# A change to a kernel

A Trainium2 kernel in raw Bass. Each change is traced through the code before it is run; then its result is given, and at the end why.

## The inputs

From the reference program:

~~~python
D_MODEL = 1024
BATCH = 1
SEQ = 512
DEPTH = 2
HEAD_DIM = 64
FOX_HEADS = 6
DIFF_HEADS = 4
DIFF_QK_DIM = 32
DIFF_V_DIM = 64
DSA_HEADS = 6
DSA_KV_DIM = 64
IDX_HEADS = 4
IDX_DIM = 64
DSA_TOPK = 256
ROPE_THETA = 500000.0
ROPE_FRACTION = 4
Q_BLOCK = 128
NORM_EPS = 1e-6
FFN_HIDDEN = -(-8 * D_MODEL // (3 * 256)) * 256
MIX_WIDTH = FOX_HEADS * HEAD_DIM + DIFF_HEADS * DIFF_V_DIM + DSA_HEADS * HEAD_DIM
SPLIT_SIZES = (
    FOX_HEADS * HEAD_DIM,
    FOX_HEADS * HEAD_DIM,
    FOX_HEADS * HEAD_DIM,
    FOX_HEADS,
    DIFF_HEADS * 2 * DIFF_QK_DIM,
    DIFF_HEADS * 2 * DIFF_QK_DIM,
    DIFF_HEADS * DIFF_V_DIM,
    DSA_HEADS * HEAD_DIM,
    DSA_KV_DIM,
    DSA_KV_DIM,
    IDX_HEADS * IDX_DIM,
    IDX_DIM,
    IDX_HEADS,
)
IN_WIDTH = sum(SPLIT_SIZES)
GRID_W = 64
CTX_LEN = 256
ROPE_THETA_2 = 10000.0
A_HEADS = 8
A_KV_HEADS = 2
A_WINDOW = 128
A_BLOCK = 128
B_HEADS = 8
B_Q_LORA = 384
B_KV_LORA = 256
B_NOPE = 64
B_ROPE = 32
B_V = 64
B_BLOCK = 128
def setup_inputs(seed=0):
    out = dict(first_inputs(seed))
    for name, value in second_inputs(seed + 1).items():
        if name != "x":
            out[name + "_2"] = value
    return out
def setup_inputs(seed=0):
    import zlib
    import numpy as np
    out = dict(_drawn_inputs(seed))
    spreads = {}
    factors = {'attn_norm': 4.018,
     'fox_qn': 8.0,
     'fox_kn': 8.0,
     'diff_qn': 8.0,
     'diff_kn': 8.0,
     'diff_lk1': 4.837,
     'diff_lq2': 2.741,
     'diff_subln': 8.0,
     'dsa_qn': 8.0,
     'dsa_kn': 8.0,
     'ffn_norm': 4.813,
     'ctx_2': 3.185,
     'ada_b_2': 8.0,
     'norm_g_2': 8.0,
     'a_sink_2': 8.0,
     'b_q_norm_g_2': 8.0,
     'b_w_uq_2': 5.306,
     'b_kv_norm_g_2': 8.0,
     'c_rpb_2': 8.0}
    for name, (base, spread) in spreads.items():
        noise = np.random.default_rng([zlib.crc32(name.encode()), seed]).standard_normal(out[name].shape)
        drawn = base * np.exp(spread * noise) if base else spread * noise
        out[name] = __import__('jax').numpy.asarray(drawn.astype(out[name].dtype))
    for name, factor in factors.items():
        out[name] = (out[name] * factor).astype(out[name].dtype)
    return out
~~~

## The kernel

This version passes the check below. Parts that the changes do not touch are left out, as marked.

~~~python
from contextlib import ExitStack
import numpy as np
import concourse.bass as bass
from concourse import mybir
F32 = mybir.dt.float32
F32R = mybir.dt.float32r
ALU = mybir.AluOpType
ACT = mybir.ActivationFunctionType
AX = mybir.AxisListType
ds = bass.ds
P = 128
DM = 1024
KD = DM // P
S = 512
# ... lines 15 to 96 left out
class Base(dict):
    def add(self, counts, times=1):
        for k, v in counts.items():
            self[k] = self[k] + v * times
# ... lines 101 to 114 left out
def build_program(nc, I, consts, out):
    ctx = ExitStack()
    with ctx:
# ... lines 118 to 150 left out
        R = X0 + KD * S * 4
# ... lines 152 to 193 left out
        square_sum = at("square_sum", [P, S], F32, R + 126976)
# ... lines 195 to 261 left out
        sig = Signals()
        sig.x_loaded = semaphore("x_loaded")
        sig.x_half0 = semaphore("x_half0")
        sig.x_half1 = semaphore("x_half1")
        sig.consts = semaphore("consts")
        sig.pad_done = semaphore("pad_done")
        sig.pad_store = semaphore("pad_store")
        sig.out_stored = semaphore("out_stored")
        sig.w_high_done = semaphore("w_high_done")
        sig.w_low_done = semaphore("w_low_done")
        sig.w_used = semaphore("w_used")
        sig.bank_done = semaphore("bank_done")
        sig.evac_act = semaphore("evac_act")
        sig.evac_vec = semaphore("evac_vec")
        sig.sq_ready = semaphore("sq_ready")
        sig.sq_added = semaphore("sq_added")
        sig.ctx_copied = semaphore("ctx_copied")
        sig.gate_scaled = semaphore("gate_scaled")
        sig.silu_scaled = semaphore("silu_scaled")
        sig.sum_step = semaphore("sum_step")
        sig.root_ready = semaphore("root_ready")
        sig.inv_ready = semaphore("inv_ready")
        sig.full_ready = semaphore("full_ready")
        sig.part_high = semaphore("part_high")
        sig.part_low = semaphore("part_low")
        sig.ctx_part = semaphore("ctx_part")
        sig.staged_ready = semaphore("staged_ready")
        sig.qk_bank = semaphore("qk_bank")
        sig.qk_ready = semaphore("qk_ready")
        sig.scores_ready = semaphore("scores_ready")
        sig.max_ready = semaphore("max_ready")
        sig.probs_ready = semaphore("probs_ready")
        sig.probs_turned = semaphore("probs_turned")
        sig.turned_ready = semaphore("turned_ready")
        sig.turned_second = semaphore("turned_second")
        sig.sum_inverse = semaphore("sum_inverse")
        sig.o_ready = semaphore("o_ready")
        sig.o_done = semaphore("o_done")
        sig.prep_act = semaphore("prep_act")
        sig.prep_vec = semaphore("prep_vec")
        sig.prep_inverse = semaphore("prep_inverse")
        sig.prep_pool = semaphore("prep_pool")
        sig.prep_pe = semaphore("prep_pe")
        sig.z_store0 = semaphore("z_store0")
        sig.z_store1 = semaphore("z_store1")
        sig.z_load0 = semaphore("z_load0")
        sig.silu_ready = semaphore("silu_ready")
        sig.prod_ready = semaphore("prod_ready")
        sig.bias_load0 = semaphore("bias_load0")
        sig.bias_load1 = semaphore("bias_load1")
        sig.bias_masked = semaphore("bias_masked")
        sig.pool_prep = semaphore("pool_prep")
        sig.mod_ready = semaphore("mod_ready")
        sig.side_landed = semaphore("side_landed")
        sig.ada_landed0 = semaphore("ada_landed0")
        sig.ada_landed1 = semaphore("ada_landed1")
        sig.ada_half = semaphore("ada_half")
        sig.ada_added = semaphore("ada_added")
        sig.ada_done = semaphore("ada_done")
        sig.ada_taken = semaphore("ada_taken")
        sig.cond_ready = semaphore("cond_ready")
        sig.x_turned = semaphore("x_turned")
        sig.x_copied = semaphore("x_copied")
        sig.idx_staged = semaphore("idx_staged")
        sig.idx_turned = semaphore("idx_turned")
        sig.idx_copied = semaphore("idx_copied")
        sig.idx_scores = semaphore("idx_scores")
        sig.idx_relu = semaphore("idx_relu")
        sig.idx_used = semaphore("idx_used")
        sig.combined = semaphore("combined")
        sig.inverse_wide = semaphore("inverse_wide")
        sig.wide_ready = semaphore("wide_ready")
        sig.o_scaled = semaphore("o_scaled")
        sig.fold_ready = semaphore("fold_ready")
        sig.fold_taken = semaphore("fold_taken")
        sig.pair_squared = semaphore("pair_squared")
        sig.pair_summed = semaphore("pair_summed")
        sig.pair_rooted = semaphore("pair_rooted")
        sig.pair_inverse = semaphore("pair_inverse")
        sig.pair_wide = semaphore("pair_wide")
        sig.pair_done = semaphore("pair_done")
        sig.keep_ready = semaphore("keep_ready")
        sig.half_scored = semaphore("half_scored")
        sig.sink_ready = semaphore("sink_ready")
        sig.sink_exp = semaphore("sink_exp")
        sig.rope_staged = semaphore("rope_staged")
        sig.keys_staged = semaphore("keys_staged")
        sig.pair_staged = semaphore("pair_staged")
# ... lines 350 to 500 left out
        class Modulation:
# ... lines 502 to 509 left out
            def multiply(self, e, B, g, half, ch):
# ... lines 511 to 513 left out
                for k in range(4 * half, 4 * half + 4):
                    ch.wait(e)
                    for v in range(2):
# ... lines 517 to 519 left out
                        else:
                            ins = e.scalar_tensor_tensor(out=acc, in0=w, scalar=c, in1=acc, op0=ALU.mult, op1=ALU.add)
# ... lines 522 to 535 left out
            def take(self, e, B, L, g):
# ... lines 537 to 539 left out
                e.tensor_tensor(mod[:].rearrange("p l k v -> p (l k) v")[:, at:at + self.SHARE, :],
                                ps[:, 7, 0:2 * self.SHARE].rearrange("p (k v) -> p k v", v=2),
                                cols[:, VEC_AT["ada_b_2"] + at:VEC_AT["ada_b_2"] + at + self.SHARE].unsqueeze(2).to_broadcast([P, self.SHARE, 2]),
                                ALU.add).then_inc(sig.ada_taken, 1)
# ... lines 544 to 621 left out
        class AddOut(Evac):
# ... lines 623 to 628 left out
            def vector(self, e, B, L, st, i, ch):
                follow, last = Base(B), self.follow and i == st.groups - 1
                follow.add(st.counts)
                for n, m, t0, nt in st.order():
# ... lines 633 to 635 left out
                    if self.gate is None:
                        e.tensor_tensor(x, ps[:, bank, 0:nt], x, ALU.add).then_inc(sig.evac_vec, 1)
                    else:
                        g = mod[:, self.gate, 16 + k, (0 if t0 == 0 else 1):(1 if t0 == 0 else 2)]
                        e.scalar_tensor_tensor(out=x, in0=ps[:, bank, 0:nt], scalar=g, in1=x, op0=ALU.mult, op1=ALU.add).then_inc(sig.evac_vec, 1)
# ... lines 641 to 677 left out
        class GateUp(Product):
# ... lines 679 to 688 left out
            def sync(self, e, B, L, ch):
                for b, i, odd in self.each(B):
# ... lines 691 to 693 left out
                    if i == 0:
                        e.wait_ge(sig.sq_ready, B["sq_ready"])
# ... lines 696 to 718 left out
            def gpsimd(self, e, B, L, ch):
                for b, i, odd in self.each(B):
                    self.evac.gpsimd(e, b, L, self, i, ch)
# ... lines 722 to 764 left out
            def gpsimd(self, e, B, L, st, i, ch):
                for m in range(2):
                    e.wait_ge(sig.silu_ready, B["silu_ready"] + m + 1)
                    e.tensor_tensor(gated[:, m, :], gated[:, m, :], inv_wide[:], ALU.mult).then_inc(sig.silu_scaled, 1)
# ... lines 769 to 776 left out
                    self.need(e, B, st, 2 + m)
                    e.tensor_tensor(gated[:, m, :], ps[:, st.bank(i, 2 + m), :], gated[:, m, :], ALU.mult).then_inc(sig.prod_ready, 1)
                for m in range(2):
                    e.wait_ge(sig.part_high, B["part_high"] + m + 1)
                    e.tensor_tensor(act_lo[:, i * 2 + m, :], gated[:, m, :], act_hi[:, i * 2 + m, :].bitcast(F32),
                                    ALU.subtract).then_inc(sig.part_low, 1)
        class WideProduct(Product):
            def __init__(self, src, kts, hi, lo, evac, paced=0):
                self.mode, self.src, self.kts, self.hi, self.lo, self.evac = "feat", src, kts, hi, lo, evac
                self.tiles, self.spill, self.tokens, self.width, self.all_banks = KD, False, S, DM, KD
                self.paced = paced
                self.pieces, self.next_size, self.groups, self.first_bank = len(kts), 2048, 1, 0
                self.counts = {"piece": self.pieces, "pair": self.pieces // 2, "w_high_done": self.pieces,
                               "w_low_done": self.pieces, "w_used": self.pieces, "bank_done": KD - 1}
                self.counts.update(evac.counts(self))
                self.per = self.counts
                self.first_size = kts[0] * DM
                assert self.pieces % 2 == 0
            def sync(self, e, B, L, ch):
                k = 0
                for j, nk in enumerate(self.kts):
                    load_piece(e, B, j, self.src(L, k, nk), nk, DM)
                    k = k + nk
            def all_cuts(self, e, B, cut):
                for j in range(1, self.pieces):
                    cut(e, B, j, self.kts[j] * DM)
                if self.next_size:
                    cut(e, B, self.pieces, self.next_size)
            def scalar(self, e, B, L, ch):
                self.all_cuts(e, B, cut_high)
            def vector(self, e, B, L, ch):
                self.all_cuts(e, B, cut_low)
                self.evac.vector(e, B, L, self, 0, ch)
            def tensor(self, e, B, L, ch):
                k = 0
                for j, nk in enumerate(self.kts):
                    need_piece(e, B, j)
                    wh = w_high[j % 2][:, 0:nk * DM].rearrange("p (k c) -> p k c", k=nk)
                    wl = w_low[j % 2][:, 0:nk * DM].rearrange("p (k c) -> p k c", k=nk)
                    first, last = j == 0, j == self.pieces - 1
                    for m in range(KD):
                        bank = self.bank(0, m)
                        if first:
                            claim(e, bank)
                        for kk in range(nk):
                            if self.paced and m == 0:
                                e.wait_ge(sig.part_low, B["part_low"] - self.paced + k + kk + 1)
                            mm = three(e, ps[:, bank, :], wh[:, kk, m * P:(m + 1) * P], wl[:, kk, m * P:(m + 1) * P],
                                       self.hi[:, k + kk, :], self.lo[:, k + kk, :], "w", first and kk == 0, last and kk == nk - 1)
                        if last:
                            release(bank, B, self.evac.taken(self, m))
                            if m < KD - 1:
                                mm.then_inc(sig.bank_done, 1)
                    mm.then_inc(sig.w_used, 1)
                    k = k + nk
        class Gained(Stage):
            chase = True
            late = ("sq_ready", "sq_added", "part_high", "part_low")
            def __init__(self, L, name, squares_, size, opens=False):
                self.opens = opens
                self.gain = lambda k: cols[:, VEC_AT[name] + L * KD + k:VEC_AT[name] + L * KD + k + 1]
                self.squares_, self.size = squares_, size
                self.counts = {"part_high": KD, "part_low": KD, "sq_ready": KD, "sq_added": KD - 1}
            def scalar(self, e, B, L, ch):
                def square(k):
                    if k >= 3:
                        e.wait_ge(sig.sq_added, B["sq_added"] + k - 2)
                    dst = square_sum[:] if k == 0 else self.squares_[:, k % 2, :]
                    e.activation(dst, x_t[:, k, :], ACT.Square).then_inc(sig.sq_ready, 1)
                for k in range(KD):
                    e.wait_ge(sig.evac_vec, B["evac_vec"] - KD + k + 1)
                    e.activation(h1_hi[:, k, :], x_t[:, k, :], ACT.Copy, scale=self.gain(k)).then_inc(sig.part_high, 1)
                    if k < KD - 2:
                        square(k)
                    if self.opens and k == 3:
                        cut_high(e, B, 0, self.size)
                cut_high(e, B, 1, self.size)
                square(KD - 2)
                square(KD - 1)
            def cut_chunk(self, e, B, k):
# ... lines 857 to 870 stand in the diff
                for t in range(NT):
                    mm = e.matmul(ps[:, 7, t:t + 1], square_sum[:, t * P:(t + 1) * P], ones[:, 0:1], start=True, stop=True)
                mm.then_inc(sig.sum_step, 1)
            def sum_wide(self, e, B):
                claim(e, 7)
                e.wait_ge(sig.sq_added, B["sq_added"])
                e.matmul(ps[:, 7, :], ones[:], square_sum[:], start=True, stop=True).then_inc(sig.sum_step, 1)
                release(7, B, ("root_ready", 1))
            def root(self, e, B, dst, src):
                e.wait_ge(sig.sum_step, B["sum_step"] + 1)
                e.activation(dst, src, ACT.Sqrt, scale=1.0 / DM, bias=eps_col[:, 0:1]).then_inc(sig.root_ready, 1)
            def root_rows(self, e, B):
                self.root(e, B, inv_rows[:], ps[:, 7, 0:NT])
            def root_wide(self, e, B):
                self.root(e, B, inv_wide[:], ps[:, 7, :])
            def invert(self, e, B, t):
                e.wait_ge(sig.root_ready, B["root_ready"] + 1)
                e.reciprocal(t, t).then_inc(sig.inv_ready, 1)
                e.wait_ge(sig.inv_ready, B["inv_ready"] + 1)
            def invert_rows(self, e, B):
                self.invert(e, B, inv_rows[:])
            def invert_wide(self, e, B):
                self.invert(e, B, inv_wide[:])
        class Norm(Stage):
            def __init__(self, ns, chunks, spans, hi, lo, groups=(KD,), chase=False):
                self.chase = chase
                self.ns, self.chunks, self.spans, self.hi, self.lo, self.groups = ns, chunks, spans, hi, lo, groups
                self.group_of = [g for g, n in enumerate(groups) for _ in range(n)]
                c, s = len(chunks), len(spans)
                self.counts = {"sq_ready": c, "sum_step": c, "root_ready": 1, "inv_ready": 1, "full_ready": c,
                               "part_high": c, "part_low": c}
            def scalar(self, e, B, L, ch):
                ns = self.ns
                for n, k in enumerate(self.chunks):
                    if n >= 2:
                        e.wait_ge(sig.sum_step, B["sum_step"] + n - 1)
                    if self.chase:
                        e.wait_ge(sig.evac_vec, B["evac_vec"] - KD + n + 1)
                    for si, (src, nt, t0, gain, shift) in enumerate(self.spans):
                        ins = e.activation(ns.sq[:, n % 2, t0:t0 + nt], src[:, k, :] if src.shape[1] > 1 else src[:, 0, :], ACT.Square)
                    ins.then_inc(sig.sq_ready, 1)
                e.wait_ge(sig.sum_step, B["sum_step"] + len(self.chunks))
                for g, size in enumerate(self.groups):
                    for si, (src, nt, t0, gain, shift) in enumerate(self.spans):
                        ins = e.activation(ns.root[:, g, t0:t0 + nt], ps[:, 2 * g + si, 0:nt], ACT.Sqrt, scale=1.0 / (size * P),
                                           bias=eps_col[:, 0:1])
                ins.then_inc(sig.root_ready, 1)
                T = sum(s[1] for s in self.spans)
                for n, k in enumerate(self.chunks):
                    e.wait_ge(sig.full_ready, B["full_ready"] + n + 1)
                    e.activation(self.hi[:, n, 0:T], ns.full[:, n % 2, 0:T], ACT.Copy).then_inc(sig.part_high, 1)
            def tensor(self, e, B, L, ch):
                for n, g in enumerate(self.group_of):
                    e.wait_ge(sig.sq_ready, B["sq_ready"] + n + 1)
                    first, last = g not in self.group_of[:n], g not in self.group_of[n + 1:]
                    for si, (src, nt, t0, gain, shift) in enumerate(self.spans):
                        mm = e.matmul(ps[:, 2 * g + si, 0:nt], ones[:], self.ns.sq[:, n % 2, t0:t0 + nt], start=first, stop=last)
                    mm.then_inc(sig.sum_step, 1)
            def vector(self, e, B, L, ch):
                ns = self.ns
                T = sum(s[1] for s in self.spans)
                e.wait_ge(sig.root_ready, B["root_ready"] + 1)
                G = len(self.groups)
                e.reciprocal(ns.inv[:, 0:G, 0:T], ns.root[:, 0:G, 0:T]).then_inc(sig.inv_ready, 1)
                e.wait_ge(sig.inv_ready, B["inv_ready"] + 1)
                def full(n):
                    k = self.chunks[n]
                    if n >= 2:
                        e.wait_ge(sig.part_low, B["part_low"] + n - 1)
                    for src, nt, t0, gain, shift in self.spans:
                        ins = e.scalar_tensor_tensor(out=ns.full[:, n % 2, t0:t0 + nt], in0=src[:, k, :], scalar=gain(L, k),
                                                     in1=ns.inv[:, self.group_of[n], t0:t0 + nt], op0=ALU.mult, op1=ALU.mult)
                        if shift:
                            ch.step(ins)
                    if self.spans[0][4]:
                        ch.wait(e)
                        for src, nt, t0, gain, shift in self.spans:
                            ins = e.tensor_scalar(ns.full[:, n % 2, t0:t0 + nt], ns.full[:, n % 2, t0:t0 + nt],
                                                  shift(L, k), None, ALU.add)
                    ins.then_inc(sig.full_ready, 1)
# ... lines 951 to 977 left out
        class WidePairs(Stage):
# ... lines 979 to 1195 left out
            def vector(self, e, B, L, ch):
                def maxima(s):
# ... lines 1198 to 1216 left out
                    for m in range(2):
# ... lines 1218 to 1221 left out
                        ch.step(e.tensor_tensor_reduce(a, a, bias, 1.0, seed2[:, c], ALU.add, ALU.max, max2[:, c]))
                        ch.wait(e)
                        e.tensor_scalar(neg_max2[:, c], max2[:, c], -1.0, None, ALU.mult).then_inc(sig.max_ready, 1)
                def sink_in(u):
# ... lines 1226 to 1228 left out
                    e.tensor_tensor(view(sink_part), view(neg_max2), bc(sink[:, x.head:x.head + 2].unsqueeze(1), [P, len(x.tiles), 2]),
                                    ALU.add).then_inc(sig.sink_ready, 1)
                def invert(u):
                    a, b = 2 * self.first[u], 2 * self.final[u] + 2
                    e.wait_ge(sig.probs_ready, B["probs_ready"] + self.final[u] + 1)
                    if self.units[u].kind == "window":
                        e.wait_ge(sig.sink_exp, B["sink_exp"] + u + 1)
                        ch.step(e.tensor_tensor(sums2[:, a:b], sums2[:, a:b], sink_part[:, a:b], ALU.add))
# ... lines 1237 to 1258 left out
                        w, i = (y.rearrange("p (r c) -> p r c", c=64) for y in (w, i))
                    e.tensor_tensor(w, i, z, ALU.mult).then_inc(sig.wide_ready, 1)
                if not self.grid:
                    for kv in range(2):
                        key = qkv_a[:, :, 512 + 64 * kv:576 + 64 * kv]
                        e.tensor_copy(key_stage[kv][:].rearrange("p t (c w) -> p t c w", c=2),
                                      bc(key.unsqueeze(2), [P, NA, 2, 64])).then_inc(sig.keys_staged, 1)
                for s in range(-1, self.N + 1):
                    if s - 1 in self.ends:
                        gate_wide(self.ends[s - 1])
                    if s in self.ends:
                        invert(self.ends[s])
                    if s + 1 < self.N:
                        maxima(s + 1)
                    if s + 1 in self.ends and self.units[self.ends[s + 1]].kind == "window":
                        sink_in(self.ends[s + 1])
                    if 0 <= s < self.N:
                        copy_probs(s)
            def gpsimd(self, e, B, L, ch):
                if not self.grid:
                    e.tensor_copy(kvx[:, :, :, 128:160], bc(k_rope.unsqueeze(2), [P, NA, BH, 32])).then_inc(sig.rope_staged, 1)
                else:
                    e.wait_ge(sig.bias_load1, B["bias_load1"] + 64)
                    mask_bias(e, 1)
                for u, x in enumerate(self.units):
                    e.wait_ge(sig.wide_ready, B["wide_ready"] + u + 1)
                    e.wait_ge(sig.o_done, B["o_done"] + u + 1)
                    e.tensor_tensor(self.o_all[:, x.chunk, x.t0:x.t0 + x.cols], o_raw2[:, 0:x.cols], wide2[:, 0:x.cols], ALU.mult).then_inc(sig.o_scaled, 1)
                    p = u + 2
                    if self.grid and p < self.U:
                        name = f"bias_load{p % 2}"
                        e.wait_ge(sems[name], B[name] + 64 * (p // 2 + p % 2))
                        mask_bias(e, p)
        def mask_bias(e, p):
            b = bias2[p % 2][:, :, 1:15, :]
            cm = con[:, CONST_AT["colmask"][0]:CONST_AT["colmask"][1]].unsqueeze(1).unsqueeze(1).to_broadcast([P, 2, 14, 64])
            e.tensor_tensor(b, b, cm, ALU.add).then_inc(sig.bias_masked, 1)
        class BiasAhead(Stage):
            counts = {"bias_load0": 64, "bias_masked": 1}
            aside = True
            def scalar(self, e, B, L, ch):
                for m in range(2):
                    for half in range(2):
                        e.dma_start(bias2[0][64 * half:64 * half + 64, m, 1:15, :], bias_source(m, half)).then_inc(sig.bias_load0, 16)
            def gpsimd(self, e, B, L, ch):
                e.wait_ge(sig.bias_load0, B["bias_load0"] + 64)
                mask_bias(e, 0)
        VEC_ROWS = [("attn_norm", 16), ("ffn_norm", 16), ("norm_g_2", 16), ("final_g_2", 8), ("b_q_norm_g_2", 3),
                    ("b_kv_norm_g_2", 2), ("c_2", 8), ("c_ctx_2", 8), ("ada_b_2", 48)]
        VEC_AT, n = {}, 0
        for name, w in VEC_ROWS:
            VEC_AT[name] = n
            n += w
        FIRST, LOADS = 3 + len(VEC_ROWS), 1 + len(ROWS) + 1
        class Start(Stage):
            counts = {"x_loaded": 16 * FIRST, "x_half0": 16, "x_half1": 16, "consts": 16 * LOADS, "x_turned": 9, "x_copied": 1,
                      "cond_ready": 2, "pool_prep": 2, "pad_store": 16, "pad_done": 16, "w_high_done": 1, "w_low_done": 1, "evac_vec": KD,
                      "prep_vec": 1}
            late = tuple(counts)
            def __init__(self, follow):
                self.follow = follow
            def sync(self, e, B, L, ch):
                first = layers[0][1]
                for half in range(2):
                    src = I["x"][0][:, 512 * half:512 * half + 512].rearrange("(t p) d -> p t d", p=P)
                    e.dma_start(x_rows[:, 0:NT, 512 * half:512 * half + 512], src).then_inc(sems[f"x_half{half}"], 16)
                    first.load(e, B, 0, 0, half)
                e.dma_start(con[:, P:], consts[:, P:]).then_inc(sig.consts, 16)
                for name, w in ROWS:
                    lo, hi = ROW_AT[name]
                    src = bass.AP(I[name].tensor, 0, [[0, P], [w, DEPTH], [1, w]])
                    e.dma_start(rows[:, :, lo:hi], src).then_inc(sig.consts, 16)
                e.dma_start(sink[:], bass.AP(I["a_sink_2"].tensor, 0, [[0, P], [1, 8]])).then_inc(sig.consts, 16)
            def gpsimd(self, e, B, L, ch):
                e.memset(pad_rows[:], 0.0).then_inc(sig.pool_prep, 1)
                e.memset(ones[:], 1.0).then_inc(sig.pool_prep, 1)
                e.wait_ge(sig.pool_prep, B["pool_prep"] + 2)
                e.dma_start(pad_rows[:, 0:15, 48:79], I["c_rpb_2"][0]).then_inc(sig.pad_done, 16)
                e.wait_ge(sig.pad_done, B["pad_done"] + 16)
                e.dma_start(pad_dram, pad_rows[:]).then_inc(sig.pad_store, 16)
# ... lines 1339 to 1344 stand in the diff
                    if k % 4 == 0:
                        e.wait_ge(sems[f"x_half{k // 4}"], B[f"x_half{k // 4}"] + 16)
                    if k == 7:
                        e.wait_ge(sig.x_copied, B["x_copied"] + 1)
                    for t in range(NT):
                        mm = e.transpose(ps[:, bank, t * P:(t + 1) * P], x_rows[:, t, k * P:(k + 1) * P], ident)
                    mm.then_inc(sig.x_turned, 1)
                    release(bank, B, ("evac_vec", k + 1))
            def vector(self, e, B, L, ch):
                follow = Base(B)
                follow.add(self.counts)
                e.memset(eps_col[:], EPS).then_inc(sig.prep_vec, 1)
                e.wait_ge(sig.x_turned, B["x_turned"] + 1)
                e.tensor_copy(cols[:], ps[:, 0, 0:127]).then_inc(sig.x_copied, 1)
                for k in range(KD):
                    e.wait_ge(sig.x_turned, B["x_turned"] + k + 2)
                    e.tensor_copy(x_t[:, k, :], ps[:, (k + 1) % 8, :]).then_inc(sig.evac_vec, 1)
                    if k:
                        self.follow.cut_chunk(e, follow, k - 1)
                    if k == 4:
                        cut_low(e, B, 0, 2048)
# ... lines 1366 to 1371 stand in the diff
                ch.step(e.tensor_tensor(sub_col[:], cols[:, 125:127], cst("sub_scale"), ALU.mult))
                ch.step(e.tensor_copy(ident_r[:], ident))
                ch.step(e.tensor_copy(band_r[:, 0:P], cst("before")))
                ch.step(e.tensor_copy(band_r[:, P:3 * P], cst("causal")[:, 256:512]))
            def scalar(self, e, B, L, ch):
                e.dma_start(con[:, 0:P], consts[:, 0:P]).then_inc(sig.x_loaded, 16)
                for name, w in VEC_ROWS:
                    src = I[name]
                    flat = src.rearrange("a b -> (a b)") if len(src.shape) == 2 else src
                    e.dma_start(vecs[VEC_AT[name]:VEC_AT[name] + w, :], flat.rearrange("(k p) -> k p", p=P)).then_inc(sig.x_loaded, 16)
                for half in range(2):
                    e.dma_start(vecs[125:127, 64 * half:64 * half + 64], I["diff_subln"]).then_inc(sig.x_loaded, 16)
                e.wait_ge(sig.x_copied, B["x_copied"] + 1)
                for v, name in enumerate(("c_2", "c_ctx_2")):
                    a = VEC_AT[name]
                    e.activation(cond[:, :, v], cols[:, a:a + 8], ACT.Silu).then_inc(sig.cond_ready, 1)
        def bc(a, shape):
            return a.to_broadcast(shape)
        def rotate(e, ch, x1, x2, c, s, tmps):
            a, b, c2, d = tmps
            ch.wait(e)
            ch.step(e.tensor_tensor(a, x1, c, ALU.mult))
            ch.step(e.tensor_tensor(b, x2, s, ALU.mult))
            ch.step(e.tensor_tensor(c2, x2, c, ALU.mult))
            ch.step(e.tensor_tensor(d, x1, s, ALU.mult))
            ch.wait(e)
            ch.step(e.tensor_tensor(x1, a, b, ALU.subtract))
            return e.tensor_tensor(x2, c2, d, ALU.add)
        NORMS = [(FQ, 12, 64, 0), (DQ, 16, 32, 12), (SQ_, 7, 64, 28)]
        SQ_AT = {FQ: 0, DQ: 768, SQ_: 1280}
        class Heads(Stage):
            counts = {"prep_act": 6, "prep_vec": 4, "prep_pe": 1, "prep_inverse": 1, "prep_pool": 1}
            def scalar(self, e, B, L, ch):
                for c, h, w, _ in NORMS:
                    e.activation(squares[:, :, SQ_AT[c]:SQ_AT[c] + h * w], proj[:, :, c:c + h * w], ACT.Square).then_inc(sig.prep_act, 1)
                e.wait_ge(sig.prep_vec, B["prep_vec"] + 1)
                ch.step(e.activation(lam[:, 2:4], lam[:, 0:2], ACT.Exp))
                ch.step(e.activation(small[:, 468:492], small[:, 444:468], ACT.Exp, scale=-1.0))
                ch.wait(e)
                e.activation(small[:, 492:516], small[:, 468:492], ACT.Ln, bias=ones[:, 0:1]).then_inc(sig.prep_act, 1)
                e.wait_ge(sig.prep_vec, B["prep_vec"] + 2)
                ss, rt = (small[:, a:a + 140].rearrange("p (t g) -> p t g", t=NT) for a in (0, 140))
                for c, h, w, g in NORMS:
                    ins = e.activation(rt[:, :, g:g + h], ss[:, :, g:g + h], ACT.Sqrt, scale=1.0 / w, bias=eps_col[:, 0:1])
                    if c != SQ_:
                        ch.step(ins)
                ins.then_inc(sig.prep_act, 1)
                e.wait_ge(sig.prep_pe, B["prep_pe"] + 1)
                e.activation(gate_t[:], ps[0:70, 0, :], ACT.Copy, scale=-1.0).then_inc(sig.prep_act, 1)
            def vector(self, e, B, L, ch):
                ch.step(e.tensor_copy(rows_l[:].unsqueeze(1), rows[:, ds(L, 1), :]))
                ch.wait(e)
                def row(name):
                    lo, hi = ROW_AT[name]
                    return rows_l[:, lo:hi]
                f = proj[:, :, FF:FF + FH]
                zf, az, lg, mn = (small[:, a:a + 24].rearrange("p (t h) -> p t h", t=NT) for a in (420, 444, 492, 516))
                lf = small[:, 640:920].rearrange("p (t c) -> p t c", t=NT)
                ch.step(e.memset(small[:, 640:920], 0.0))
                ch.step(e.tensor_tensor(zf, f, bc(row("fox_fb").unsqueeze(1), [P, NT, FH]), ALU.add))
                ch.step(e.tensor_tensor_reduce(small[:, 588:620], row("diff_lq1"), row("diff_lk1"), 1.0, 0.0, ALU.mult, ALU.add, lam[:, 0:1]))
                ch.wait(e)
                ch.step(e.tensor_tensor_reduce(small[:, 588:620], row("diff_lq2"), row("diff_lk2"), 1.0, 0.0, ALU.mult, ALU.add, lam[:, 1:2]))
                ch.step(e.tensor_scalar(mn, zf, 0.0, None, ALU.min))
                e.scalar_tensor_tensor(out=az, in0=zf, scalar=-1.0, in1=zf, op0=ALU.mult, op1=ALU.max).then_inc(sig.prep_vec, 1)
                ss, inv = (small[:, a:a + 140].rearrange("p (t g) -> p t g", t=NT) for a in (0, 280))
                for n, (c, h, w, g) in enumerate(NORMS):
                    e.wait_ge(sig.prep_act, B["prep_act"] + n + 1)
                    s4 = squares[:, :, SQ_AT[c]:SQ_AT[c] + h * w].rearrange("p t (h w) -> p t h w", h=h)
                    ins = e.reduce_sum(ss[:, :, g:g + h], s4, AX.X)
                    if c != SQ_:
                        ch.step(ins)
                ins.then_inc(sig.prep_vec, 1)
                e.wait_ge(sig.prep_act, B["prep_act"] + 4)
                ch.wait(e)
                ch.step(e.tensor_tensor(lf[:, :, 0:FH], mn, lg, ALU.subtract))
                e.tensor_tensor(lf[:, :, 64:64 + FH], mn, lg, ALU.subtract).then_inc(sig.prep_vec, 1)
                ch.step(e.tensor_tensor(gate_sel[:].rearrange("p (h w) -> p h w", h=FH), bc(ident[0:70, 0:FH].unsqueeze(2), [70, FH, P]),
                                        bc(ident[0:70, 64:64 + FH].unsqueeze(2), [70, FH, P]), ALU.add))
                ch.step(e.tensor_tensor(lam[:, 4:5], lam[:, 3:4], lam[:, 2:3], ALU.subtract))
# ... lines 1452 to 1478 left out
            def gpsimd(self, e, B, L, ch):
                c, h, w, g = NORMS[1]
                x = proj[:, :, c:c + h * w].rearrange("p t (h w) -> p t h w", h=h)
                inv = small[:, 280:420].rearrange("p (t g) -> p t g", t=NT)[:, :, g:g + h]
                e.wait_ge(sig.prep_inverse, B["prep_inverse"] + 1)
                alone(e)
                ch.step(e.tensor_tensor(x, x, bc(inv.unsqueeze(3), [P, NT, h, w]), ALU.mult))
                ch.wait(e)
                alone(e)
                for n, name in enumerate(("diff_qn", "diff_kn")):
                    lo, hi = ROW_AT[name]
                    y = x[:, :, 8 * n:8 * n + 8, :]
                    ins = e.tensor_tensor(y, y, bc(rows_l[:, lo:hi].unsqueeze(1).unsqueeze(1), [P, NT, 8, w]), ALU.mult)
                    if n == 0:
                        ch.step(ins)
                ins.then_inc(sig.prep_pool, 1)
# ... lines 1495 to 1502 left out
        class Index(Stage):
# ... lines 1504 to 1526 left out
            def gpsimd(self, e, B, L, ch):
                k = proj[:, :, IK:IK + 64]
                e.tensor_copy(idx_keys[:].rearrange("p t (c w) -> p t c w", c=2),
                              k.unsqueeze(2).to_broadcast([P, NT, 2, 64])).then_inc(sig.idx_staged, 1)
# ... lines 1531 to 1540 left out
            def vector(self, e, B, L, ch):
                causal = cst("causal")
                ch.step(e.tensor_copy(keep_mask[:, 0, 0:P], causal[:, 384:512]))
                for n, (t, h) in enumerate(self.order):
# ... lines 1545 to 1550 left out
                    add = causal[:, 512 - w:512] if h == 0 else sc
                    e.scalar_tensor_tensor(out=sc, in0=relu_s[:, n % 2, 0:w], scalar=proj[:, t, IW + h:IW + h + 1],
                                               in1=add, op0=ALU.mult, op1=ALU.add).then_inc(sig.idx_used, 1)
# ... lines 1554 to 1832 left out
            def gpsimd(self, e, B, L, ch):
                def spread(dst, src):
                    return e.tensor_copy(dst[:].rearrange("p t (m d) -> p (t m) d", m=2), bc(src.unsqueeze(2), [P, 2 * NT, 64]))
                key = proj[:, :, SK:SK + 64]
                e.tensor_copy(keys_twice[:].rearrange("p t (c w) -> p t c w", c=2),
                              bc(key.unsqueeze(2), [P, NT, 2, 64])).then_inc(sig.keys_staged, 1)
                for u, x in enumerate(self.units):
                    e.wait_ge(sig.sum_inverse, B["sum_inverse"] + u + 1)
                    if u >= 2:
                        e.wait_ge(sig.inverse_wide, B["inverse_wide"] + u - 1)
                    if u == 9:
                        e.wait_ge(sig.pair_wide, B["pair_wide"] + 2)
                    spread(inv_stage[u % 2], sums_inv[:, 2 * NT * u:2 * NT * (u + 1)]).then_inc(sig.staged_ready, 1)
                    if x.kind == "diff" and x.n == 2 or x.kind == "dsa" and x.n == 0:
                        c = 0 if x.kind == "diff" else 1
                        e.wait_ge(sig.fold_taken, B["fold_taken"] + 2 * (c + 1))
                        e.tensor_tensor(o_diff_sq[:, c, :], o_diff[:, c, :], o_diff[:, c, :], ALU.mult).then_inc(sig.pair_squared, 1)
                    if u == 8:
                        e.wait_ge(sig.pair_inverse, B["pair_inverse"] + 1)
                        e.wait_ge(sig.inverse_wide, B["inverse_wide"] + 9)
                        for c in range(2):
                            spread(inv_stage[c], pair_inv[:, 8 * c:8 * c + 8]).then_inc(sig.pair_staged, 1)
                    e.wait_ge(sig.wide_ready, B["wide_ready"] + u + 1)
                    e.wait_ge(sig.o_done, B["o_done"] + u + 1)
                    dst = wide1[u % 2][:] if x.kind == "diff" else o_all1[:, x.chunk, :]
                    e.tensor_tensor(dst, o_raw1[u % 2][:], wide1[u % 2][:], ALU.mult).then_inc(sig.o_scaled, 1)
# ... lines 1859 to 1891 left out
        class ModNorm(Stage):
            chase = True
            late = ("part_high", "part_low", "full_ready", "sq_ready", "sq_added")
            def __init__(self, l, sum_bank, wide_banks, context=None):
# ... lines 1896 to 1899 left out
                self.counts = {"sq_ready": self.nv * KD, "sq_added": self.nv * (KD - 1), "sum_step": 1, "root_ready": 1, "inv_ready": 1,
# ... lines 1901 to 1907 left out
            def cut_chunk(self, e, B, k):
                for src, nt, t0, v in self.summed if k else ():
                    e.wait_ge(sig.sq_ready, B["sq_ready"] + self.nv * k + v + 1)
                    if k > 1:
                        e.wait_ge(sig.sq_added, B["sq_added"] + self.nv * (k - 2) + v + 1)
                    total = mod_sum[:, t0:t0 + nt]
                    e.tensor_tensor(total, total, self.squared(k, t0, nt), ALU.add).then_inc(sig.sq_added, 1)
            def cut_piece(self, e, B):
                pass
            def scalar(self, e, B, L, ch):
                if not self.context:
                    e.activation(stat[:, 0:1], eps_col[:, 0:1], ACT.Sqrt)
                for k in range(KD):
                    for src, nt, t0, v in self.summed:
                        e.wait_ge(sig.evac_vec, B["evac_vec"] + self.nv * (k - KD) + v + 1)
                        if k >= 3:
                            e.wait_ge(sig.sq_added, B["sq_added"] + self.nv * (k - 3) + v + 1)
                        e.activation(self.squared(k, t0, nt), src[:, k, :], ACT.Square).then_inc(sig.sq_ready, 1)
                if self.context:
                    earlier = Base(B)
                    earlier.add(self.context.counts, -1)
# ... lines 1929 to 1940 left out
            def tensor(self, e, B, L, ch):
                claim(e, self.sum_bank)
                e.wait_ge(sig.sq_added, B["sq_added"] + self.nv * (KD - 1))
# ... lines 1944 to 1954 left out
            def vector(self, e, B, L, ch):
# ... lines 1956 to 1971 left out
                def low(k):
                    e.wait_ge(sig.part_high, B["part_high"] + k + 1)
                    for src, nt, t0, v in self.halves:
                        ins = e.scalar_tensor_tensor(out=h2_lo[:, k, t0:t0 + nt], in0=mod_full[:, k % 2, t0:t0 + nt], scalar=self.shift(k, v),
                                                     in1=h2_hi[:, k, t0:t0 + nt].bitcast(F32), op0=ALU.add, op1=ALU.subtract)
# ... lines 1977 to 1986 left out
        class ModGain(Stage):
# ... lines 1988 to 1990 left out
            def vector(self, e, B, L, ch):
# ... lines 1992 to 1995 left out
                e.scalar_tensor_tensor(out=m, in0=m, scalar=1.0, in1=bc(g, [P, DEPTH, KD, 2]), op0=ALU.add, op1=ALU.mult).then_inc(sig.mod_ready, 1)
# ... lines 1997 to 2009 left out
        class Finish(Norm):
            def __init__(self, ns):
                g = VEC_AT["final_g_2"]
                super().__init__(ns, list(range(KD)), [(x_t, S, 0, lambda L, k: cols[:, g + k:g + k + 1], None)], None, None, chase=True)
                self.counts = {"sq_ready": KD, "sum_step": KD, "root_ready": 1, "inv_ready": 1, "full_ready": KD,
                               "x_turned": NT, "x_copied": NT, "out_stored": 16 * NT}
            def scalar(self, e, B, L, ch):
                for k in range(KD):
# ... lines 2018 to 2020 left out
                    e.activation(self.ns.sq[:, k % 2, 0:S], x_t[:, k, :], ACT.Square).then_inc(sig.sq_ready, 1)
# ... lines 2022 to 2076 left out
        def from_in(mode, c0, width, evac, w="ab_in_w_2", **kw):
# ... lines 2078 to 2183 left out
        def enter(e, B, before, but=()):
            for n in sorted({n for s in before for n, v in s.counts.items() if v and n not in STREAM + but}):
                e.wait_ge(sems[n], B[n])
        def run(e, engine, ch, barrier=True):
# ... lines 2188 to 2191 left out
            B.update({"bias_load0": 0, "bias_load1": 0, "z_load0": 0, "pad_done": 0, "pad_store": 0, "piece": 0, "pair": 0, "w_high_done": 0, "w_low_done": 2, "w_used": 2})
            def play(e, B, L, stages, before):
                for s in stages:
# ... lines 2195 to 2207 left out
                    B.add(s.counts)
# ... lines 2209 to 2224 left out
        SIGNALS = {
            "sync": ["consts", "x_half0", "x_half1", "side_landed", "ada_landed0", "ada_landed1", "out_stored"],
            "scalar": ["x_loaded", "turned_second", "o_done", "sq_ready", "root_ready", "part_high", "qk_ready", "probs_ready", "prep_act", "z_store0",
# ... lines 2228 to 2232 left out
            "gpsimd": ["sq_added", "silu_scaled", "idx_staged", "prep_pool", "staged_ready", "bias_masked", "pool_prep", "o_scaled", "pair_squared", "pair_staged", "rope_staged"],
# ... lines 2234 to 2272 left out
~~~

## The check

Each version is built for the chip and then run in the instruction-level simulator with its race detector on. The run must end, and the outputs must be finite and agree with the reference within bounds. A version can fail by a data race, a semaphore race, a deadlock, NaN or inf, wrong values, a read of memory that it has not written, or a refusal by the build. The simulator fills memory that was never written with NaN and refuses most reads of bytes that still belong to an earlier tile.

## Change 1, to the kernel above

~~~diff
--- before.py
+++ after.py
@@ -857,14 +857,17 @@
                 e.wait_ge(sig.part_high, B["part_high"] + k + 1)
                 e.scalar_tensor_tensor(out=h1_lo[:, k, :], in0=x_t[:, k, :], scalar=self.gain(k), in1=h1_hi[:, k, :].bitcast(F32),
                                        op0=ALU.mult, op1=ALU.subtract).then_inc(sig.part_low, 1)
+                if 1 < k < KD - 1:
+                    self.add(e, B, k - 1)
+            def add(self, e, B, k):
+                e.wait_ge(sig.sq_ready, B["sq_ready"] + k + 1)
+                if k > 1:
+                    e.wait_ge(sig.sq_added, B["sq_added"] + k - 1)
+                e.tensor_tensor(square_sum[:], square_sum[:], self.squares_[:, k % 2, :], ALU.add).then_inc(sig.sq_added, 1)
             def cut_piece(self, e, B):
                 cut_low(e, B, 1, self.size)
-            def gpsimd(self, e, B, L, ch):
-                for k in range(1, KD):
-                    e.wait_ge(sig.sq_ready, B["sq_ready"] + k + 1)
-                    if k > 1:
-                        e.wait_ge(sig.sq_added, B["sq_added"] + k - 1)
-                    e.tensor_tensor(square_sum[:], square_sum[:], self.squares_[:, k % 2, :], ALU.add).then_inc(sig.sq_added, 1)
+                for k in (KD - 2, KD - 1):
+                    self.add(e, B, k)
             def sum_rows(self, e, B):
                 claim(e, 7)
                 e.wait_ge(sig.sq_added, B["sq_added"])
@@ -1339,6 +1342,7 @@
                 e.wait_ge(sig.pad_store, B["pad_store"] + 16)
             def tensor(self, e, B, L, ch):
                 e.wait_ge(sig.x_loaded, B["x_loaded"] + 16 * FIRST)
+                e.wait_ge(sig.pool_prep, B["pool_prep"] + 2)
                 e.transpose(ps[:, 0, 0:127], vecs[:], ident[0:127, 0:127]).then_inc(sig.x_turned, 1)
                 for k in range(KD):
                     bank = (k + 1) % 8
@@ -1366,6 +1370,7 @@
                 self.follow.cut_chunk(e, follow, KD - 1)
                 self.follow.cut_piece(e, follow)
                 e.wait_ge(sig.consts, B["consts"] + 16 * LOADS)
+                e.wait_ge(sig.pad_store, B["pad_store"] + 16)
                 for name, scale in (("fox_qn", 0.125), ("dsa_qn", 0.125), ("diff_qn", 32 ** -0.5)):
                     lo, hi = ROW_AT[name]
                     ch.step(e.tensor_scalar(rows[:, :, lo:hi], rows[:, :, lo:hi], scale, None, ALU.mult))
~~~

### Trace

1. The hunks.
- Hunk 1 (`Gained`): the `gpsimd` method is removed. Its seven adds into `square_sum` become `add(e, B, k)`, called on VectorE from `cut_chunk` (for 1 < k < 7, with index k−1) and from `cut_piece` (indices 6 and 7, after `cut_low`). Touches `square_sum`, `squares_[:, k % 2]`, `sq_ready`, `sq_added`.
- Hunk 2 (`Start.tensor`): new `wait_ge(sig.pool_prep, B + 2)` before the first transpose.
- Hunk 3 (`Start.vector`): new `wait_ge(sig.pad_store, B + 16)` after the `consts` wait.

2. Count of adds. `cut_chunk` with k = 2..6 gives add(1)..add(5), and `cut_piece` gives add(6), add(7). That is seven increments, equal to `"sq_added": KD - 1` = 7. In `Start.vector` the chunks run k−1 = 0..6 in the loop, then `cut_chunk(e, follow, KD - 1)`, then `cut_piece`, so the order is 1..7. The matching calls in `AddOut.vector` are left out.

3. Can the new waits on VectorE close a cycle with ScalarE? Counts are relative to the base. ScalarE's order is copy0, sq0, copy1, sq1, ..., copy5, sq5, copy6, copy7, `cut_high(1)`, sq6, sq7. Copy k waits for `evac_vec` k+1 of the eight. square(k) for k ≥ 3 waits `sq_added >= k − 2`.
- Trip k=3 of `Start.vector`: evacuate chunk 3, `cut_chunk(2)`, then add(1) waits `sq_ready >= 2`. sq1 needs only evacuation 1, already issued.
- Trip k=4: `cut_chunk(3)` waits `part_high >= 4`. Copy3 follows sq2, which has no wait. add(2) waits `sq_ready >= 3` and `sq_added >= 1`, both produced earlier.
- Trip k=5: `cut_chunk(4)` needs copy4, behind sq3, which needs add(1), issued two trips back. add(3) needs sq3.
- Trip k=7: `cut_chunk(6)` needs copy6, behind sq5, which needs add(3). add(5) needs sq5.
- After the loop: `cut_chunk(7)` needs copy7. `cut_piece` runs `cut_low(1)`, which follows `cut_high(1)` as before. add(6) waits `sq_ready >= 7`, and sq6 needs `sq_added >= 4`, issued. add(7) waits 8, and sq7 needs 5, issued.
The deferral of adds 6 and 7 matches the deferral of sq6 and sq7, and every printed wait is met by an earlier instruction.

4. `cut_high(e, B, 0, ...)` at k == 3 under `opens` now stands in front of copy4 and sq4. Copy4 already gated `cut_chunk(4)` on VectorE, and sq3 precedes the cut, so adds 1 to 5 depend on nothing past it that VectorE did not already wait for. The body of `cut_high` is left out.

5. Ordering on `square_sum` and the two square slots.
- add(1) reads `square_sum` from sq0 and slot 1 from sq1: `sq_ready >= 2` covers both.
- add(k) reads what add(k−1) wrote on the same engine. The Trainium skill, "VectorE: DVE Perf Modes", warns that a same-engine read-after-write needs a semaphore. The line `wait_ge(sig.sq_added, B["sq_added"] + k - 1)` supplies it: 1 for add(2), 3 for add(4), 6 for add(7).
- Slot reuse: sq3 rewrites slot 1 after `sq_added >= 1` (add(1) done), sq6 rewrites slot 0 after 4 (add(4)), sq7 rewrites slot 1 after 5 (add(5)).
- `sum_wide` and `sum_rows` wait on `sq_added` at the base after this stage, so on all seven.
Each conflicting pair has its semaphore.

6. Legality. The add is an fp32 `tensor_tensor` with SBUF operands over all 128 partitions from partition 0, so both inputs start in quadrant 0 and the quadrant hang does not apply. `SIGNALS` lists `sq_added` under `"gpsimd"`, but `ModNorm.cut_chunk` has the same VectorE-side form, and the code that consumes `SIGNALS` is left out.

7. One incrementer or two for `sq_added`? With the move, the printed increments come from `Gained.add` and `ModNorm.cut_chunk`, both reached through `cut_chunk` or `cut_piece` on the vector stream. Each add waits for its predecessor's count, so values 1..7 each have one possible source. ScalarE's waits for k − 2 stay unambiguous.

8. What did the removed block order for others? Its waits were `sq_ready` 2..8 and `sq_added` 1..6 on GpSimd.
(a) Outward. `Start.gpsimd` ends with `wait_ge(sig.pad_store, ... + 16)`, and `late = tuple(counts)` suggests that the next entry skips Start's semaphores. The first GpSimd add came after that wait and after `pool_prep >= 2`. TensorE's wait on `sq_added` therefore implied that `ones` was set and the pad DMAs had landed. That chain is cut.
- `ones` on TensorE: hunk 2 waits `pool_prep >= 2`, both memsets, ahead of all matmuls. The memsets have no prior wait, so this cannot stall for good.
- `ones` on ScalarE (`bias=ones[:, 0:1]` in `Heads`): ScalarE waits `x_copied`, which follows `x_turned`, which follows hunk 2.
- `pad_rows` and `pad_dram`: hunk 3 makes VectorE wait for the full 16 of `pad_store`. Every later VectorE increment carries it onward. `pad_store` depends only on GpSimd's own chain, so the wait is met. `pool_prep >= 2` is the total of its two increments.

9. A gap in the pad ordering? VectorE's adds, `h1_lo` writes and `cut_low` calls in Start come before the hunk 3 wait. A clash needs `pad_rows` to alias one of these. The `h1_lo`, `cut_low` and ScalarE writes to `square_sum` and `squares_` were already unordered with the pad store in the earlier version, so they cannot alias. The adds write only `square_sum`. TensorE's sum into bank 7 and the root that follows are now ahead of that ordering. A clash there needs `pad_rows` to alias `inv_rows`. The addresses are left out.

10. Inward: what GpSimd loses. It no longer learns of `sq_ready` 8 and `sq_added` 6. Its next printed work has its own waits: `prep_inverse` in `Heads`, and `silu_ready` in the gate evacuation, which follows the product. `inv_wide` there is read under waits that the diff does not touch. `Index.gpsimd` opens without a wait but follows `Heads.gpsimd` and a stage entry through `enter`. `GateUp.sync` waits `sq_ready` itself. How `play` treats `late` names is left out.

11. Neighbours on VectorE. Each add follows a `scalar_tensor_tensor` into `h1_lo`, a `cut_low` or the add before it, and some are followed by a PSUM evacuation into `x_t`. Apart from the add before it, which step 5 covers, none shares bytes with `square_sum` or `squares_` in the printed lines. The summation order 1..7 is unchanged, so the values stay the same up to engine rounding.

12. Weighing. The counts agree, no cycle appears in step 3, and both orderings that rode on GpSimd's adds are restored explicitly. The riskiest new access is the read of `ones` in `sum_rows` and `sum_wide` with the GpSimd chain gone, closed by `wait_ge(sig.pool_prep, B["pool_prep"] + 2)`. The residual risk is an alias of `pad_rows` or a use of `SIGNALS` in unprinted lines. The version should pass.

Verdict before the run: it passes the check (chance of passing: 80 in 100).

### Result

The version passed the check. It also gave the right result on a Trainium2 chip.

## Why change 1 passed

A near version failed with a data race:

~~~text
RaceCondition: Single-core race (core 0)
READ(ones_56) without proper synchronization with prior op WRITE(ones_56) which is Pool instruction #7, but this READ is only synchronized with Pool instructions through #5.
Prior Instruction I-20653 :  PL Memset out=[dt.float32@ones_56_set:[[128, 128], [1, 128]]] mode=Const constant=1065353216  update:S[pool_prep]++1
Current Instruction I-7908 :  PE Matmult wait:S[sq_added]>=8 out=[dt.float32@ps_set+3584:[[4096, 128], [1, 1]]] in=[dt.float32@ones_56_set:[[128, 128], [1, 1]], dt.float32@square_sum_116_set:[[512, 128], [1, 128]]] start_tensor_calc=True stop_tensor_calc=True tile_size=(128, 128) tile_position=(0, 0) 
~~~

From that version to this one:

~~~diff
--- before.py
+++ after.py
@@ -1343,4 +1343,5 @@
             def tensor(self, e, B, L, ch):
                 e.wait_ge(sig.x_loaded, B["x_loaded"] + 16 * FIRST)
+                e.wait_ge(sig.pool_prep, B["pool_prep"] + 2)
                 e.transpose(ps[:, 0, 0:127], vecs[:], ident[0:127, 0:127]).then_inc(sig.x_turned, 1)
                 for k in range(KD):
@@ -1370,4 +1371,5 @@
                 self.follow.cut_piece(e, follow)
                 e.wait_ge(sig.consts, B["consts"] + 16 * LOADS)
+                e.wait_ge(sig.pad_store, B["pad_store"] + 16)
                 for name, scale in (("fox_qn", 0.125), ("dsa_qn", 0.125), ("diff_qn", 32 ** -0.5)):
                     lo, hi = ROW_AT[name]
~~~

The weak spot is TensorE's read of `ones`. Before the change, GpSimd did the adds after its own `e.wait_ge(sig.pool_prep, B["pool_prep"] + 2)`, so the `sq_added` wait in `sum_rows` also ordered `e.memset(ones[:], 1.0)` before the matmul. With the adds on VectorE, `sq_added` no longer follows GpSimd's memsets. The same `pool_prep` wait, added at the head of `Start.tensor`, counts both memsets and restores the order.

The near version lacks that line. It also lacks the `pad_store` wait, but that wait stands on VectorE after all seven adds, so `sq_added` does not carry it to this matmul. Its message names the pair: I-20653, the memset of `ones_56` (Pool instruction #7), and I-7908, a matmul that waits only on `sq_added` and is synchronized with Pool only through #5. Its output at +3584 (7 × 512, bank 7, one column) with `square_sum` matches `sum_rows`.

The rule is in the Trainium skill, "Trainium Architecture — The Big Picture": engines run in parallel and synchronize only through semaphores. The near version on a chip: not run; nothing printed orders that pair there.

The moved adds hold by the code: five from `cut_chunk` and two from `cut_piece` make seven, equal to `KD - 1`. Each waits on `sq_ready`, and adds 2 to 7 also wait on the previous `sq_added`. Adds 6 and 7 follow `cut_low`, as squares 6 and 7 follow `cut_high`.

The trace in hindsight. Step 8 decided it: it found the cut chain and the `pool_prep` wait that restores it, the pair the message names.

Step 9 is partly false: "The `h1_lo`, `cut_low` ... were already unordered with the pad store". Earlier, square(3) waited `sq_added >= 1`, which followed GpSimd's `pad_store` wait. So `h1_lo` chunks 4 to 7 and `cut_low(e, B, 1, self.size)` were ordered after it; chunks 0 to 3 were not. The same sentence is also false for ScalarE's squares 3 to 7 into `squares_`, which came after that `sq_added` wait; it holds for squares 0 to 2.

Steps 2 (`AddOut.vector`), 4 (`cut_high`), 6 (`SIGNALS`, shape of `squares_`), 8 and 10 (`late`) and 9 (addresses) rested on left-out lines. The pass settles them for this check: no race, deadlock or refusal was reported.

To carry over. When work that increments a semaphore moves to another engine, list what the old engine had already waited for before those increments, such as its own memsets. Check that each waiter on that semaphore that reads those bytes still has a semaphore path from their writer.
